# A change to a kernel

A Trainium2 kernel in Tile for eight cores. Each change is traced through the code before it is run; then its result is given, and at the end why.

## The inputs

From the reference program:

~~~python
D_MODEL = 1024
BATCH = 1
SEQ = 512
DEPTH = 1
HEAD_DIM = 64
D_MIX = D_MODEL
D_MIX_A = D_MIX // 2
D_MIX_B = D_MIX - D_MIX_A
N_HEADS_A = D_MIX_A // HEAD_DIM
DIFF_QK_DIM = HEAD_DIM // 2
N_HEADS_B = D_MIX_B // HEAD_DIM
GQA_GROUP = 4
N_KV_B = N_HEADS_B // GQA_GROUP
D_FF = ((8 * D_MODEL // 3 + 127) // 128) * 128
GRID_W = 64
ROPE_THETA = 10000.0
ROPE_AXIS_DIM = HEAD_DIM // 2
N_BUCKETS = 32
MAX_DISTANCE = 128
Q_BLOCK = 128
EPS = 1e-6
COLS_QA = N_HEADS_A * 2 * DIFF_QK_DIM
COLS_KA = N_HEADS_A * 2 * DIFF_QK_DIM
COLS_VA = N_HEADS_A * HEAD_DIM
COLS_QB = N_HEADS_B * HEAD_DIM
COLS_KB = N_KV_B * HEAD_DIM
COLS_VB = N_KV_B * HEAD_DIM
D_IN_PROJ = COLS_QA + COLS_KA + COLS_VA + COLS_QB + COLS_KB + COLS_VB
kernel_name = "hybrid_diffattn_gqa_axialrope_macaron"
_first_inputs = setup_float32
_narrow_inputs = setup_float32
~~~

The reference program's inputs, by name, type and shape, before any split over the cores:

~~~text
x: bfloat16 [1, 512, 1024]
ffn1_norm: bfloat16 [1, 1024]
ffn1_w_gate: bfloat16 [1, 1024, 2816]
ffn1_w_up: bfloat16 [1, 1024, 2816]
ffn1_w_down: bfloat16 [1, 2816, 1024]
mix_norm: bfloat16 [1, 1024]
w_in: bfloat16 [1, 1024, 2304]
lambda_q1: bfloat16 [1, 32]
lambda_k1: bfloat16 [1, 32]
lambda_q2: bfloat16 [1, 32]
lambda_k2: bfloat16 [1, 32]
diff_subln: bfloat16 [1, 64]
q_norm: bfloat16 [1, 64]
k_norm: bfloat16 [1, 64]
rel_bias: bfloat16 [32, 8]
w_out: bfloat16 [1, 1024, 1024]
ffn2_norm: bfloat16 [1, 1024]
ffn2_w_gate: bfloat16 [1, 1024, 2816]
ffn2_w_up: bfloat16 [1, 1024, 2816]
ffn2_w_down: bfloat16 [1, 2816, 1024]
final_norm: bfloat16 [1024]
~~~

## The kernel

This version passes the check below. Parts that the changes do not touch are left out, as marked.

~~~python
import math
from contextlib import ExitStack
import numpy as np
import ml_dtypes
import concourse.bass as bass
from concourse import mybir
F32 = mybir.dt.float32
BF = mybir.dt.bfloat16
HF = mybir.dt.float16
AF = mybir.ActivationFunctionType
OP = mybir.AluOpType
AX = mybir.AxisListType
# ... lines 13 to 24 left out
def _consts():
    bf, hf = ml_dtypes.bfloat16, np.float16
    c = {}
    ident = np.eye(128)
    blk = np.zeros((128, 128))
    blk[:64, :64] = 1
    blk[64:, 64:] = 1
    sel2 = np.zeros((128, 4, 128))
    for R in range(8):
        for q in range(16):
            for h in range(4):
                sel2[R * 16 + q, h, (R // 4) * 64 + q * 4 + h] = 1
    c["cb"] = np.concatenate([blk, ident[::-1]], axis=1).astype(bf)
    c["cs"] = sel2.reshape(128, 512).astype(bf)
    rot = np.zeros((128, 128))
    for i in range(0, 128, 2):
        rot[i + 1, i] = -1.0
        rot[i, i + 1] = 1.0
    pos = np.arange(512)
    inv = 10000.0 ** (-np.arange(0, 32, 2, dtype=np.float32) / 32)
    ang = np.concatenate([(pos // 64)[:, None] * inv, (pos % 64)[:, None] * inv], axis=1)
    ang = np.repeat(ang, 2, axis=1).T
    sel1 = np.zeros((128, 32))
    for R in range(8):
        for q in range(16):
# ... lines 50 to 56 stand in the diff
    large = np.minimum(large, 15)
    bk = np.where(rel > 0, 16, 0) + np.where(n < 8, n, large)
    c["coh"] = (bk[None, :] == np.arange(32)[:, None]).astype(bf)
    c["cpair"] = np.kron(np.eye(32), np.ones((4, 4))).astype(np.float32)
    return c
def kernel(tc, ins, outs):
    with tc.manual_schedule():
        _body(tc, ins, outs)
def _emit_scheduled(ops, free, lat=0.2):
    by = {o["name"]: o for o in ops}
    users = {n: [] for n in by}
    for o in ops:
        for d in o["deps"]:
            users[d].append(o["name"])
    prio = {}
    def rank(n):
        if n not in prio:
            prio[n] = by[n]["dur"] + max((rank(u) + lat for u in users[n]), default=0.0)
        return prio[n]
    for n in by:
        rank(n)
    for n in by:
        prio[n] += by[n]["boost"]
    free = dict(free)
    eng_free, end, left, order, pend = {}, {}, set(by), [], []
    now = 0.0
    while left:
        for t, tag in [p for p in pend if p[0] <= now + 1e-9]:
            free[tag] += 1
            pend.remove((t, tag))
        started = False
        for n in sorted(left, key=lambda n: (-prio[n], n)):
            o = by[n]
            if eng_free.get(o["eng"], 0.0) > now + 1e-9:
                continue
            if any(d not in end or end[d] + (lat if by[d]["eng"] != o["eng"] else 0.05) > now + 1e-9 for d in o["deps"]):
                continue
            if any(free[a] < 1 for a in o["alloc"]):
                continue
            for a in o["alloc"]:
                free[a] -= 1
            end[n] = now + o["dur"]
            eng_free[o["eng"]] = end[n]
            for a in o["free"]:
                pend.append((end[n] + lat, a))
            order.append(n)
            left.remove(n)
# ... lines 104 to 109 stand in the diff
    nc = tc.nc
    out = outs[0]
    V, A, T, G, SP = nc.vector, nc.scalar, nc.tensor, nc.gpsimd, nc.sync
    cst = _consts()
    with ExitStack() as es:
        wp = es.enter_context(tc.sbuf_pool(name="wp", bufs=1))
        sb = es.enter_context(tc.sbuf_pool(name="sb", bufs=1))
        wk = es.enter_context(tc.sbuf_pool(name="wk", bufs=4))
        ps = es.enter_context(tc.psum_pool(name="ps", bufs=1))
        def bank(shape, dtype=F32, name="bank"):
            return ps.tile(shape, dtype, tag="bank", bufs=6, name=name)
        def aux(shape, dtype=F32, name="aux"):
            return ps.tile(shape, dtype, tag="aux", bufs=2, name=name)
# ... lines 123 to 125 left out
        def const(name, dt, eng, after=None):
            arr = cst[name]
            d = nc.inline_tensor(arr, name=name)
            tl = sb.tile(list(arr.shape), dt, name=name)
            i = eng.dma_start(out=tl[:], in_=d[:])
            if after is not None:
                sync_dep(i, after)
            return tl
        A.preload_act_table_set("natural_log_exp_and_others")
        wz = sb.tile([128, 512], BF, name="wz")
        V.memset(wz[:], 0.0)
        grow = sb.tile([24, 128], BF, name="grow")
        G.dma_start(out=grow[0:8, :], in_=ins["ffn1_norm"][0].rearrange("(c p) -> c p", p=128))
        ident = sb.tile([128, 128], BF, name="ident")
        G.memset(ident[:], 0.0)
        G.affine_select(out=ident[:], in_=ident[:], compare_op=OP.not_equal, fill=1.0, base=0,
                        pattern=[[-1, 128]], channel_multiplier=1)
        rb = sb.tile([32, 1], BF, name="rb")
        G.dma_start(out=rb[:], in_=ins["rel_bias"][:, :])
        coh = const("coh", BF, G)
        G.dma_start(out=grow[8:16, :], in_=ins["mix_norm"][0].rearrange("(c p) -> c p", p=128))
        G.dma_start(out=grow[16:24, :], in_=ins["ffn2_norm"][0].rearrange("(c p) -> c p", p=128))
        xt = [sb.tile([128, 1024], BF, name=f"x{t}") for t in range(2)]
        SP.dma_start(out=xt[0][:], in_=ins["x"][0, 0:128, :])
        SP.dma_start(out=xt[1][:], in_=ins["x"][0, 128:256, :])
        wgu1 = wp.tile([128, 8, 1408], BF, name="wgu1", tag="wgu")
        def load_gu(dst, wg, wu, groups, first=None):
            for lo, hi in groups:
                r = slice(lo * 128, hi * 128)
                q = [SP.dma_start(out=dst[:, lo:hi, 0:704], in_=wg[0, r, :].rearrange("(c p) f -> p c f", p=128)),
                     SP.dma_start(out=dst[:, lo:hi, 768:1408], in_=wu[0, r, 0:640].rearrange("(c p) f -> p c f", p=128))]
                if hi == 8:
                    q.append(SP.dma_start(out=dst[:, :, 704:768], in_=wu[0, :, 640:704].rearrange("(c p) f -> p c f", p=128)))
# ... lines 159 to 161 left out
        def load_d(dst, wd):
            SP.dma_start(out=dst[:, 0:5, :], in_=wd[0, 0:640, :].rearrange("(b p) d -> p b d", p=128))
            SP.dma_start(out=dst[64:128, 5, :], in_=wd[0, 640:704, :])
        load_gu(wgu1, ins["ffn1_w_gate"], ins["ffn1_w_up"], ((0, 1), (1, 2), (2, 4), (4, 6), (6, 8)))
        ones = sb.tile([128, 128], BF, name="ones")
        G.memset(ones[:], 1.0)
        wd1 = wp.tile([128, 6, 1024], BF, name="wd1")
        G.memset(wd1[0:64, 5, :], 0.0)
        load_d(wd1, ins["ffn1_w_down"])
        sel1 = const("csel", HF, SP)[:]
        pid = SP.partition_id()
        kvo = SP.snap((pid // 4) * 64)
        ho = SP.snap(pid * 64)
        wi = wp.tile([128, 8, 384], BF, name="wi")
        w_in = ins["w_in"][0]
        for k, off in enumerate([ho, 512 + ho, 1536 + ho, 2048 + kvo, 1024 + ho, 2176 + kvo]):
            SP.dma_start(out=wi[:, :, k * 64:(k + 1) * 64],
                         in_=w_in[:, bass.ds(off, 64)].rearrange("(c p) f -> p c f", p=128))
        epst = sb.tile([128, 2], F32, name="epst")
        G.memset(epst[:, 0:1], EPS)
        G.memset(epst[:, 1:2], EPS / 16)
        ones32 = sb.tile([128, 128], F32, name="ones32")
        G.memset(ones32[:], 1.0)
        e0 = sb.tile([128, 1], F32, name="e0")
        G.memset(e0[:], 1.0 / 128)
        gsf = sb.tile([128, 1], F32, name="gsf")
        G.memset(gsf[64:128], 1.0)
        wd2 = wp.tile([128, 6, 1024], BF, name="wd2")
        G.memset(wd2[0:64, 5, :], 0.0)
        hT = sb.tile([128, 6, 256], HF, name="hT")
        G.memset(hT[0:64, 5, :], 0.0)
        h2 = sb.tile([128, 6, 256], BF, name="h2")
        G.memset(h2[0:64, 5, :], 0.0)
        lamv = sb.tile([128, 4, 32], BF, name="lamv")
        for k, nm in enumerate(["lambda_q1", "lambda_k1", "lambda_q2", "lambda_k2"]):
            G.dma_start(out=lamv[:, k, :], in_=ins[nm][0:1, :].broadcast_to([128, 32]))
        gqk = sb.tile([128, 1], BF, name="gqk")
        G.dma_start(out=gqk[0:64], in_=ins["q_norm"][0].rearrange("(p o) -> p o", o=1))
        G.dma_start(out=gqk[64:128], in_=ins["k_norm"][0].rearrange("(p o) -> p o", o=1))
        gsl = sb.tile([128, 1], BF, name="gsl")
        G.dma_start(out=gsl[0:64], in_=ins["diff_subln"][0].rearrange("(p o) -> p o", o=1))
# ... lines 203 to 212 stand in the diff
        def warm(n, name):
            pw = bank([128, 512], name=name)
            for _ in range(n):
                T.matmul(pw[:], lhsT=wz[:, 0:128], rhs=wz[:], start=True, stop=True, skip_group_check=True)
        warm(6, "pw0")
        ss0 = sb.tile([128, 2], F32, name="ss0")
        junk = sb.tile([128, 1024], BF, name="junk", tag="junk0")
        junkv = sb.tile([128, 1024], BF, name="junkv", tag="junk1")
        A.activation(out=junk[:], in_=xt[0][:], func=AF.Square, accum_out=ss0[:, 0:1])
        xnT = sb.tile([128, 8, 256], HF, name="xnT")
        gT = sb.tile([128, 3, 8], F32, name="gT")
        pT = [bank([128, 4, 256], BF, name=f"pT{k}") for k in range(2)]
        for c in range(8):
            T.transpose(pT[c // 4][:, c % 4, 0:128], xt[0][:, c * 128:(c + 1) * 128], ident[:])
        pg = aux([128, 8], BF, name="pg")
        T.transpose(pg[:], grow[0:8, :], ident[0:8, 0:8])
        g1f = sb.tile([128, 8], F32, name="g1f")
        V.tensor_scalar(out=g1f[:], in0=pg[:], scalar1=1.0 / 16, scalar2=None, op0=OP.mult)
        for c in range(8):
            T.transpose(pT[c // 4][:, c % 4, 128:256], xt[1][:, c * 128:(c + 1) * 128], ident[:])
        for c in range(8):
            if c >= 4:
                A.activation(out=xnT[:, c, :], in_=pT[c // 4][:, c % 4, :], func=AF.Copy, scale=g1f[:, c:c + 1])
            else:
                V.tensor_scalar(out=xnT[:, c, :], in0=pT[c // 4][:, c % 4, :], scalar1=g1f[:, c:c + 1], scalar2=None, op0=OP.mult)
        V.tensor_tensor_reduce(out=junkv[:], in0=xt[1][:], in1=xt[1][:], scale=1.0, scalar=0.0,
                               op0=OP.mult, op1=OP.add, accum_out=ss0[:, 1:2])
        r0 = sb.tile([128, 2], F32, name="r0")
        lnexp(r0[:], ss0[:], 1.0 / 1024)
        A.preload_act_table_set("silu_and_others")
        r16 = sb.tile([128, 2], F32, name="r16")
        V.tensor_scalar(out=r16[:], in0=r0[:], scalar1=16.0, scalar2=None, op0=OP.mult)
        dg = sb.tile([128, 2, 128], F32, name="dg")
        for t in range(2):
            V.tensor_scalar(out=dg[:, t, :], in0=ident[:], scalar1=r16[:, t:t + 1], scalar2=None, op0=OP.mult)
        r128 = sb.tile([128, 2], F32, name="r128")
        V.tensor_scalar(out=r128[:], in0=r0[:], scalar1=128.0, scalar2=None, op0=OP.mult)
        def gu(acc, w, rhs, b, c):
            o = acc[b][:] if b < 5 else acc[b][:]
            if b < 5:
                T.matmul(o[:, 0:256], lhsT=w[:, c, b * 128:(b + 1) * 128], rhs=rhs(c),
                         start=(c == 0), stop=(c == 7), skip_group_check=True)
                T.matmul(o[:, 256:512], lhsT=w[:, c, 768 + b * 128:896 + b * 128], rhs=rhs(c),
                         start=False, stop=(c == 7), skip_group_check=True)
            else:
                T.matmul(o[:, 0:256], lhsT=w[:, c, 640:768], rhs=rhs(c),
                         start=(c == 0), stop=(c == 7), skip_group_check=True)
        def finish(acc, b, rbt, ht, hs):
            lo = 0 if b < 5 else 64
            n = 128 if b < 5 else 64
            tg = wk.tile([128, 256], F32, name="tg", tag="e0")
            V.tensor_tensor(out=tg[lo:128], in0=acc[b][0:n, 0:256], in1=rbt[0:n, :], op=OP.mult)
            s = wk.tile([128, 256], F32, name="sg", tag="e1")
            A.activation(out=s[lo:128], in_=tg[lo:128], func=AF.Silu)
            def second():
                u = acc[b][:, 256:512] if b < 5 else acc[b][64:128, 0:256]
                V.scalar_tensor_tensor(out=ht[lo:128, b, :], in0=s[lo:128], scalar=hs, in1=u, op0=OP.mult, op1=OP.mult)
            return second
        def swiglu(w, rhs, rbt, ht, hs, KO, M, mid):
            acc = [bank([128, 512], name=f"acc{b}") for b in range(6)]
            for c in range(KO):
                for b in range(5):
                    gu(acc, w, rhs, b, c)
                if c == M - 1:
                    mid()
            prev = None
            for b in range(6):
                for c in range(KO if b < 5 else 0, 8):
                    gu(acc, w, rhs, b, c)
                nxt = finish(acc, b, rbt, ht, hs)
                if prev is not None:
                    prev()
                prev = nxt
            prev()
        rb1 = sb.tile([128, 256], F32, name="rb1")
        gmx = sb.tile([128, 8, 1], F32, name="gmx")
        bvec = sb.tile([1, 1024], BF, name="bvec")
# ... lines 290 to 296 stand in the diff
            V.tensor_scalar(out=gmx[:, :, 0], in0=gT[:, 1, :], scalar1=1.0 / 16, scalar2=None, op0=OP.mult)
            prb = aux([128, 256], name="prb")
# ... lines 299 to 304 stand in the diff
                T.matmul(pbs[k][:], lhsT=rb[:], rhs=coh[:, k * 512:(k + 1) * 512], start=True, stop=True)
                A.activation(out=bvec[:, k * 512:(k + 1) * 512], in_=pbs[k][:], func=AF.Copy)
            SP.dma_start(out=bdram[:].rearrange("(o f) -> o f", o=1), in_=bvec[:])
            SP.dma_start(out=bw[:], in_=bass.AP(bdram, 0, [[1, 128], [1, 896]]))
        swiglu(wgu1, lambda c: xnT[:, c, :], rb1, hT, 0.25, 6, 3, mid1)
        A.preload_act_table_set("natural_log_exp_and_others")
        part1 = [[sb.tile([128, 512], HF, name=f"part1_{t}{d}", tag=f"part{t}{d}") for d in range(2)] for t in range(2)]
        rc1 = [[sb.tile([128, 512], HF, name=f"rc1_{t}{d}") for d in range(2)] for t in range(2)]
        hall = [[sb.tile([128, 8, 128], HF, name=f"hall{t}{k}") for k in range(2)] for t in range(2)]
        rall = [sb.tile([128, 8, 32], HF, name=f"rall{t}") for t in range(2)]
        oall = sb.tile([128, 8, 64], BF, name="oall")
# ... lines 316 to 328 left out
        x1p = [bank([128, 8, 2, 16], name=f"x1p{t}") for t in range(2)]
        x1v = [x1p[t][:].rearrange("p c a q -> p c (a q)") for t in range(2)]
        hnT = sb.tile([128, 2, 8, 32], HF, name="hnT")
        sq1 = sb.tile([128, 2, 8, 32], BF, name="sq1")
        x1s = sb.tile([128, 8, 64], F32, name="x1s")
        r1 = sb.tile([128, 2, 32], HF, name="r1")
        r1f = sb.tile([128, 2, 32], F32, name="r1f")
        rnat = sb.tile([128, 512], HF, name="rnat")
        bt = sb.tile([128, 896], F32, name="bt")
        gate = []
        def down1(t, d, bs, pd):
            for b in bs:
                T.matmul(pd[:], lhsT=hT[:, b, t * 128:(t + 1) * 128], rhs=wd1[:, b, d * 512:(d + 1) * 512],
                         start=(b == 0), stop=(b == 5))
        def share1(t, d, pd):
            V.scalar_tensor_tensor(out=part1[t][d][:], in0=pd[:], scalar=r128[:, t:t + 1],
                                   in1=xt[t][:, d * 512:(d + 1) * 512], op0=OP.mult, op1=OP.add)
            send(rc1[t][d], part1[t][d][:], rearrange="R (S q) f -> S (R q) f")
        def gather_x1(t):
            for c in range(8):
                T.matmul(x1p[t][:, c, :, :], lhsT=rc1[t][c // 4][:, (c % 4) * 128:(c % 4 + 1) * 128], rhs=sel1, start=True, stop=True, skip_group_check=True)
            for k in range(2):
                ck = slice(4 * k, 4 * k + 4)
                V.tensor_tensor(out=hnT[:, t, ck], in0=x1v[t][:, ck], in1=gmx[:, ck].broadcast_to([128, 4, 32]), op=OP.mult)
                send(hall[t][k], hnT[:, t, ck].rearrange("p c f -> p (c f)"), repeat="R p f -> S p R f")
            A.activation(out=sq1[:, t], in_=x1v[t], func=AF.Square, scale=1.0 / 16)
        def norm_x1(t):
            pss = aux([128, 32], name="pss1")
            for c in range(8):
                gate.append(T.matmul(pss[:], lhsT=ones, rhs=sq1[:, t, c, :], start=(c == 0), stop=(c == 7)))
            A.activation(out=r1f[:, t], in_=pss[:], func=AF.Ln, bias=epst[:, 1:2], scale=1.0 / 1024)
            A.activation(out=r1[:, t], in_=r1f[:, t], func=AF.Exp, scale=-0.5)
            send(rall[t], r1[:, t], repeat="R p f -> S p R f")
            for a in range(2):
                A.activation(out=x1s[:, :, (2 * a + t) * 16:(2 * a + t + 1) * 16], in_=x1v[t][:, :, a * 16:(a + 1) * 16], func=AF.Copy, scale=0.25)
        def nat_r(t):
            for a in range(2):
                V.tensor_copy(out=rnat[:, (2 * a + t) * 128:(2 * a + t + 1) * 128].rearrange("p (r i) -> p r i", r=8),
                              in_=rall[t][:].rearrange("p r (a i) -> p a r i", a=2)[:, a])
        def proj(p, k, t):
            po = p[:].rearrange("p (a t r i) -> p t a r i", a=2, t=2, r=8)[:, t]
            for c in range(8):
                T.matmul(po, lhsT=wi[:, c, k * 128:(k + 1) * 128],
                         rhs=hall[t][c // 4][:].rearrange("p r (c a i) -> p c a r i", a=2, i=16)[:, c % 4],
                         start=(c == 0), stop=(c == 7), skip_group_check=True)
        for t, d in ((0, 0), (0, 1), (1, 0)):
            pd = bank([128, 512], name="pd1")
            down1(t, d, range(6), pd)
            share1(t, d, pd)
        for h in range(2):
            hs = slice(512 + h * 256, 768 + h * 256)
            pd = bank([128, 256], name="pd1h")
            for b in range(6):
                T.matmul(pd[:], lhsT=hT[:, b, 128:256], rhs=wd1[:, b, hs], start=(b == 0), stop=(b == 5))
            V.scalar_tensor_tensor(out=part1[1][1][:, h * 256:(h + 1) * 256], in0=pd[:], scalar=r128[:, 1:2],
                                   in1=xt[1][:, hs], op0=OP.mult, op1=OP.add)
            if h == 0:
                gather_x1(0)
        send(rc1[1][1], part1[1][1][:], rearrange="R (S q) f -> S (R q) f")
        norm_x1(0)
        lsum = sb.tile([128, 2], F32, name="lsum")
        ljunk = sb.tile([128, 32], F32, name="ljunk")
        for k in range(2):
            V.tensor_tensor_reduce(out=ljunk[:], in0=lamv[:, 2 * k, :], in1=lamv[:, 2 * k + 1, :], scale=1.0, scalar=0.0,
                                   op0=OP.mult, op1=OP.add, accum_out=lsum[:, k:k + 1])
        lexp = sb.tile([128, 2], F32, name="lexp")
        A.activation(out=lexp[:], in_=lsum[:], func=AF.Exp)
# ... lines 396 to 403 stand in the diff
        pB = bank([128, 512], name="pB")
        proj(pA, 0, 0)
        gather_x1(1)
# ... lines 407 to 421 stand in the diff
            sync_dep(i, gate[-1])
        wgu2 = wp.tile([128, 8, 1408], BF, name="wgu2", tag="wgu")
        load_gu(wgu2, ins["ffn2_w_gate"], ins["ffn2_w_up"], ((0, 2), (2, 4), (4, 6), (6, 8)), gate[-1])
        x2z = sb.tile([128, 8, 2, 32, 4], BF, name="x2z")
# ... lines 426 to 451 stand in the diff
            def deco(f):
# ... lines 453 to 628 stand in the diff
        xs = [sb.tile([128, 2, 4, 4, 32], BF, name=f"xs{k}", tag=f"junk{k}") for k in range(2)]
        x2 = sb.tile([128, 8, 64], F32, name="x2")
        sq2 = sb.tile([128, 8, 64], BF, name="sq2")
        for k in range(2):
            for c0 in (4 * k, 4 * k + 2):
              for c in (c0, c0 + 1):
                for r in range(8):
                    gate.append(T.matmul(pYs[c // 2][:, c % 2, :], lhsT=wo[:, r, c * 128:(c + 1) * 128], rhs=oall[:, r, :],
                             start=(r == 0), stop=(r == 7), skip_group_check=True))
                if c == 0:
                    sync_dep(SP.dma_start(out=wd2[:, 0:2, :], in_=ins["ffn2_w_down"][0, 0:256, :].rearrange("(b p) d -> p b d", p=128)), gate[-8])
              for c in (c0, c0 + 1):
                V.scalar_tensor_tensor(out=xs[k][:, :, 0, c % 4, :], in0=pYs[c // 2][:, c % 2, :].rearrange("p (a t) -> p a t", a=2), scalar=gT[:, 2, c:c + 1],
                                       in1=x1g[:, c, :].rearrange("p (a t) -> p a t", a=2), op0=OP.mult, op1=OP.add)
            A.activation(out=xs[k][:, :, 3, :, :], in_=xs[k][:, :, 0, :, :], func=AF.Copy)
            for j in (1, 2):
                V.tensor_copy(out=xs[k][:, :, j, :, :], in_=xs[k][:, :, 0, :, :])
            send(xall[k], xs[k][:].rearrange("p a j c t -> p (a j) (c t)"), rearrange="R p S f -> S p R f")
            ck = slice(4 * k, 4 * k + 4)
            for m in (2 * k, 2 * k + 1):
                V.tensor_tensor(out=x2[:, 2 * m:2 * m + 2, :], in0=pYs[m][:], in1=x1s[:, 2 * m:2 * m + 2, :], op=OP.add)
            A.activation(out=sq2[:, ck, :], in_=x2[:, ck, :], func=AF.Square)
        for t in range(2):
            for a in range(2):
                for h in range(4):
                    G.tensor_copy(out=x2z[:, 2 * h:2 * h + 2, t, a * 16:(a + 1) * 16, h], in_=x2[:, 2 * h:2 * h + 2, (2 * a + t) * 16:(2 * a + t + 1) * 16])
# ... lines 655 to 660 left out
        def mid2():
            pss = aux([128, 64], name="pss2")
            for c in range(8):
                i = T.matmul(pss[:], lhsT=ones, rhs=sq2[:, c, :], start=(c == 0), stop=(c == 7))
            q = [SP.dma_start(out=wd2[64:128, 5, :], in_=ins["ffn2_w_down"][0, 640:704, :]),
                 SP.dma_start(out=wd2[:, 2:5, :], in_=ins["ffn2_w_down"][0, 256:640, :].rearrange("(b p) d -> p b d", p=128)),
                 SP.dma_start(out=gf[:], in_=bass.AP(ins["final_norm"], 0, [[0, 32], [256, 4], [1, 256]]))]
            late.extend([const("cs", BF, SP)[:], const("cpair", F32, SP)])
# ... lines 669 to 671 left out
            lnexp(r2[:], pss[:], 1.0 / 1024)
            A.preload_act_table_set("silu_and_others")
            rs2 = sb.tile([128, 2, 4, 32], F32, name="rs2")
            for j in range(4):
                (V if j % 2 else G).tensor_copy(out=rs2[:, :, j, :], in_=r2[:].rearrange("p (a t) -> p a t", a=2))
            send(rall2, rs2[:].rearrange("p a j t -> p (a j) t"), rearrange="R p S f -> S p R f")
# ... lines 678 to 684 left out
        V.tensor_scalar(out=rcol[:], in0=prc[:], scalar1=0.5, scalar2=None, op0=OP.mult)
# ... lines 686 to 734 left out
~~~

## The check

Each version is built for the chip and then run in the instruction-level simulator with its race detector on. The run must end, and the outputs must be finite and agree with the reference within bounds. A version can fail by a data race, a semaphore race, a deadlock, NaN or inf, wrong values, a read of memory that it has not written, or a refusal by the build. The simulator fills memory that was never written with NaN and refuses most reads of bytes that still belong to an earlier tile. Tile gives a tile its slot at its first write; tiles of one tag take their slots in the order in which the code first writes them, while other ready work may be reordered; a deadlock over slots is found when the kernel is built.

## Change 1, to the kernel above

~~~diff
--- before.py
+++ after.py
@@ -50,7 +50,7 @@
             sel1[R * 16 + q, (R // 4) * 16 + q] = 1
     c["csel"] = sel1.astype(hf)
     c["cf"] = np.concatenate([rot, np.concatenate([np.cos(ang)] * 2), np.concatenate([np.sin(ang)] * 2)], axis=1).astype(hf)
-    rel = np.arange(1024) - 511
+    rel = 511 - np.arange(1024)
     n = np.abs(rel)
     nf = np.maximum(n, 1).astype(np.float32)
     large = 8 + (np.log(nf / np.float32(8)) / np.float32(math.log(16)) * np.float32(8)).astype(np.int32)
@@ -104,6 +104,7 @@
             started = True
         if not started:
             now += 0.01
+            assert now < 100, sorted(left)
     for n in order:
         by[n]["f"]()
 def _body(tc, ins, outs):
@@ -203,10 +204,21 @@
         gf = sb.tile([128, 256], BF, name="gf")
         cb = const("cb", BF, SP)
         blk, flip = cb[:, 0:128], cb[:, 128:256]
+        cf = const("cf", HF, SP)
+        rot, cos, sin = cf[:, 0:128], cf[:, 128:640], cf[:, 640:1152]
+        kz = [sb.tile([128, 512], HF, name=f"kz{m}") for m in range(3)]
+        for m in range(3):
+            G.memset(kz[m][:], 0.0)
+        vb = sb.tile([128, 4, 2, 65], BF, name="vb")
+        G.memset(vb[:], 1.0)
+        e0h = sb.tile([128, 1], HF, name="e0h")
+        G.memset(e0h[:], 1.0 / 128)
         gqf = sb.tile([128, 1], F32, name="gqf")
         G.tensor_scalar(out=gqf[0:64], in0=gqk[0:64], scalar1=0.125, scalar2=None, op0=OP.mult)
         G.tensor_scalar(out=gqf[64:128], in0=gqk[64:128], scalar1=1.0, scalar2=None, op0=OP.mult)
         G.tensor_scalar(out=gsf[0:64], in0=gsl[0:64], scalar1=0.8, scalar2=None, op0=OP.mult)
+        rotg = sb.tile([128, 128], HF, name="rotg")
+        cosg = sb.tile([128, 512], HF, name="cosg")
         def lnexp(outt, ss, scale, eps=0):
             A.activation(out=outt, in_=ss, func=AF.Ln, bias=epst[0:ss.shape[0], eps:eps + 1], scale=scale)
             A.activation(out=outt, in_=outt, func=AF.Exp, scale=-0.5)
@@ -290,7 +302,6 @@
         bdram = nc.dram_tensor("bias_vec", [1024], BF)
         bw = sb.tile([128, 896], BF, name="bw")
         def mid1():
-            bias_vec()
             pg = aux([128, 24], BF, name="pg")
             T.transpose(pg[:], grow[:], ident[0:24, 0:24])
             V.tensor_copy(out=gT[:].rearrange("p k c -> p (k c)"), in_=pg[:])
@@ -299,6 +310,7 @@
             for t in range(2):
                 T.matmul(prb[:, t * 128:(t + 1) * 128], lhsT=ones32[:], rhs=dg[:, t, :], start=True, stop=True, skip_group_check=True)
             V.tensor_copy(out=rb1[:], in_=prb[:])
+            bias_vec()
         def bias_vec():
             pbs = [aux([1, 512], name="pb") for k in range(2)]
             for k in range(2):
@@ -396,8 +408,8 @@
         nlam = sb.tile([128, 1], F32, name="nlam")
         V.tensor_tensor(out=nlam[:], in0=lexp[:, 1:2], in1=lexp[:, 0:1], op=OP.subtract)
         V.tensor_scalar(out=nlam[:], in0=nlam[:], scalar1=-0.2, scalar2=None, op0=OP.add)
-        Dl = sb.tile([128, 128], F32, name="Dl")
-        V.tensor_scalar(out=Dl[:], in0=ident[:], scalar1=nlam[:], scalar2=None, op0=OP.mult)
+        G.tensor_scalar(out=rotg[:], in0=rot, scalar1=gqf[:], scalar2=None, op0=OP.mult)
+        G.tensor_scalar(out=cosg[:], in0=cos, scalar1=gqf[:], scalar2=None, op0=OP.mult)
         warm(2, "pw1")
         pA = bank([128, 512], name="pA")
         pV = bank([128, 512], name="pV")
@@ -407,15 +419,15 @@
         proj(pB, 1, 0)
         norm_x1(1)
         nat_r(0)
-        for lo, hi in ((0, 512), (512, 896)):
+        for lo, hi in ((0, 4), (4, 7)):
             pb = aux([128, 512], name="pbt")
-            T.matmul(pb[:, 0:hi - lo], lhsT=flip, rhs=bw[:, lo:hi], start=True, stop=True)
-            A.activation(out=bt[:, lo:hi], in_=pb[:, 0:hi - lo], func=AF.Copy)
+            for j in range(lo, hi):
+                T.matmul(pb[:, (j - lo) * 128:(j - lo + 1) * 128], lhsT=bw[:, 768 - 128 * j:896 - 128 * j], rhs=flip,
+                         start=True, stop=True, skip_group_check=True)
+            A.activation(out=bt[:, lo * 128:hi * 128], in_=pb[:, 0:(hi - lo) * 128], func=AF.Copy)
         proj(pV, 2, 0)
         nat_r(1)
         proj(pA, 0, 1)
-        cf = const("cf", HF, SP, gate[-1])
-        rot, cos, sin = cf[:, 0:128], cf[:, 128:640], cf[:, 640:1152]
         wo = wp.tile([128, 8, 1024], BF, name="wo")
         for lo in (0, 64):
             i = SP.dma_start(out=wo[lo:lo + 64], in_=ins["w_out"][0, lo * 8:lo * 8 + 512, :].rearrange("(r p) d -> p r d", p=64))
@@ -426,26 +438,26 @@
         G.memset(x2z[:], 0.0)
         x1g = sb.tile([128, 8, 64], F32, name="x1g")
         qk = sb.tile([128, 512], HF, name="qk")
-        kT = sb.tile([64, 512], HF, name="kT")
-        qr = sb.tile([128, 512], F32, name="qr")
+        qr = sb.tile([128, 512], HF, name="qr")
         sqB = sb.tile([128, 512], BF, name="sqB")
+        rcv = sb.tile([128, 4], F32, name="rcv")
         vT = sb.tile([128, 512], BF, name="vT")
-        vb = sb.tile([128, 4, 128], BF, name="vb")
-        rB = sb.tile([128, 512], F32, name="rB")
-        qn = sb.tile([128, 512], HF, name="qn")
+        rB = sb.tile([128, 512], HF, name="rB")
+        rBf = sb.tile([128, 512], F32, name="rBf", tag="junk0")
         t1 = sb.tile([128, 512], HF, name="t1")
         t2 = sb.tile([128, 512], HF, name="t2")
+        t3 = sb.tile([128, 512], HF, name="t3")
         qkB = sb.tile([128, 512], HF, name="qkB")
-        kBT = sb.tile([64, 512], HF, name="kBT")
-        z = sb.tile([128, 4, 3], F32, name="z")
         rz = sb.tile([128, 4, 3], F32, name="rz")
+        c2 = sb.tile([128, 4], F32, name="c2")
         nm = sb.tile([128, 4, 3], F32, name="nm")
         oA = sb.tile([128, 4, 64], F32, name="oA")
+        o1 = sb.tile([128, 4, 64], F32, name="o1")
         osb = sb.tile([128, 4, 128], BF, name="osb")
         osend = sb.tile([128, 8, 4, 16], BF, name="osend")
-        sqA = sb.tile([128, 4, 64], F32, name="sqA")
+        sqA = sb.tile([128, 64], BF, name="sqA")
         ssA = sb.tile([128, 4], F32, name="ssA")
-        rA = sb.tile([128, 4, 1], F32, name="rA")
+        rA = sb.tile([128, 4], F32, name="rA")
         st = {}
         ops = []
         def op(name, eng, dur, deps, alloc=(), free=(), boost=0):
@@ -453,176 +465,186 @@
                 ops.append(dict(name=name, eng=eng, dur=dur, deps=deps, alloc=alloc, free=free, f=f, boost=boost))
                 return f
             return deco
-        @op("pV", "PE", 1.05, [], boost=3)
+        @op("pB", "PE", 1.05, [], boost=7)
+        def _():
+            proj(pB, 1, 1)
+        @op("pV", "PE", 1.05, ["pB"], boost=0)
         def _():
             proj(pV, 2, 1)
-        @op("pB", "PE", 1.05, [], boost=7)
-        def _():
-            proj(pB, 1, 1)
-        @op("qk", "V", 0.6, [], free=("bank",))
-        def _():
-            V.scalar_tensor_tensor(out=qk[:], in0=pA[:], scalar=32 ** -0.25, in1=rnat[:], op0=OP.mult, op1=OP.mult)
-        @op("kT", "V", 0.2, ["qk"])
-        def _():
-            V.tensor_copy(out=kT[:], in_=qk[64:128, :])
-        @op("vT", "V", 0.6, ["pV"], free=("bank",), boost=5)
-        def _():
-            V.tensor_tensor(out=vT[:], in0=pV[:], in1=rnat[:], op=OP.mult)
-        @op("qr", "V", 0.6, ["pB"], free=("bank",), boost=7)
-        def _():
-            V.tensor_tensor(out=qr[:], in0=pB[:], in1=rnat[:], op=OP.mult)
-        @op("sqB", "A", 0.52, ["qr"], boost=7)
-        def _():
-            A.activation(out=sqB[:], in_=qr[:], func=AF.Square)
-        @op("pvt", "PE", 0.3, ["vT"], alloc=("aux",), boost=5)
+        @op("prcv", "PE", 0.15, [], alloc=("aux",))
+        def _():
+            st["prcv"] = aux([128, 4], name="prcv")
+            for g in range(4):
+                T.matmul(st["prcv"][:, g:g + 1], lhsT=rnat[:, g * 128:(g + 1) * 128], rhs=e0h[:], start=True, stop=True, skip_group_check=True)
+        @op("rcv", "V", 0.07, ["prcv"], free=("aux",))
+        def _():
+            V.tensor_copy(out=rcv[:], in_=st["prcv"][:])
+        @op("vT", "A", 0.5, ["pV"], free=("bank",), boost=7)
+        def _():
+            A.activation(out=vT[:], in_=pV[:], func=AF.Copy)
+        @op("pvt", "PE", 0.25, ["vT"], alloc=("aux",))
         def _():
             st["pvt"] = aux([128, 4, 128], BF, name="pvt")
             for g in range(4):
                 T.transpose(st["pvt"][:, g, :], vT[:, g * 128:(g + 1) * 128], ident[:])
-        @op("vb", "A", 0.48, ["pvt"], free=("aux",), boost=5)
-        def _():
-            A.activation(out=vb[:], in_=st["pvt"][:], func=AF.Copy)
+        @op("vb", "A", 0.9, ["pvt", "rcv"], free=("aux",))
+        def _():
+            for g in range(4):
+                A.activation(out=vb[:, g, :, 0:64], in_=st["pvt"][:, g, :].rearrange("p (h v) -> p h v", h=2), func=AF.Copy, scale=rcv[:, g:g + 1])
+        @op("qk", "V", 0.6, [], free=("bank",), boost=20)
+        def _():
+            V.scalar_tensor_tensor(out=qk[:], in0=pA[:], scalar=32 ** -0.25, in1=rnat[:], op0=OP.mult, op1=OP.mult)
+        @op("kz0", "V", 0.2, ["qk"], boost=20)
+        def _():
+            V.tensor_copy(out=kz[0][0:32, :], in_=qk[64:96, :])
+        @op("kz1", "A", 0.5, ["qk"], boost=20)
+        def _():
+            A.activation(out=kz[1][32:64, :], in_=qk[96:128, :], func=AF.Copy)
+        @op("qr", "V", 0.6, ["pB"], free=("bank",), boost=7)
+        def _():
+            V.tensor_tensor(out=qr[:], in0=pB[:], in1=rnat[:], op=OP.mult)
+        @op("sqB", "A", 0.52, ["qr"], boost=7)
+        def _():
+            A.activation(out=sqB[:], in_=qr[:], func=AF.Square)
+        @op("t1", "G", 0.7, ["qr"], boost=7)
+        def _():
+            G.tensor_tensor(out=t1[:], in0=qr[:], in1=cosg[:], op=OP.mult)
+        @op("prot", "PE", 0.27, ["qr"], alloc=("bank",), boost=7)
+        def _():
+            st["prot"] = bank([128, 512], name="prot")
+            T.matmul(st["prot"][:], lhsT=rotg[:], rhs=qr[:], start=True, stop=True)
+        @op("t2", "V", 0.6, ["prot"], free=("bank",), boost=5)
+        def _():
+            V.tensor_tensor(out=t2[:], in0=st["prot"][:], in1=sin, op=OP.mult)
+        @op("t3", "G", 0.7, ["t1", "t2"], boost=7)
+        def _():
+            G.tensor_tensor(out=t3[:], in0=t1[:], in1=t2[:], op=OP.add)
         @op("pssB", "PE", 0.27, ["sqB"], alloc=("bank",), boost=7)
         def _():
             st["pssB"] = bank([128, 512], name="pssB")
             T.matmul(st["pssB"][:], lhsT=blk, rhs=sqB[:], start=True, stop=True)
-        @op("rB", "A", 1.1, ["pssB"], free=("bank",), boost=7)
-        def _():
-            lnexp(rB[:], st["pssB"][:], 1.0 / 64)
-        @op("qn", "V", 0.66, ["rB"], boost=7)
-        def _():
-            V.scalar_tensor_tensor(out=qn[:], in0=qr[:], scalar=gqf[:], in1=rB[:], op0=OP.mult, op1=OP.mult)
-        @op("prot", "PE", 0.27, ["qn"], alloc=("bank",), boost=7)
-        def _():
-            st["prot"] = bank([128, 512], name="prot")
-            T.matmul(st["prot"][:], lhsT=rot, rhs=qn[:], start=True, stop=True)
-        @op("t1", "V", 0.335, ["qn"], boost=7)
-        def _():
-            V.tensor_tensor(out=t1[:], in0=qn[:], in1=cos, op=OP.mult)
-        @op("t2", "V", 0.6, ["prot"], free=("bank",), boost=7)
-        def _():
-            V.tensor_tensor(out=t2[:], in0=st["prot"][:], in1=sin, op=OP.mult)
-        @op("qkB", "V", 0.335, ["t1", "t2"], boost=7)
-        def _():
-            V.tensor_tensor(out=qkB[:], in0=t1[:], in1=t2[:], op=OP.add)
+        @op("rB", "A", 1.1, ["pssB"], free=("bank",), boost=5)
+        def _():
+            A.activation(out=rBf[:], in_=st["pssB"][:], func=AF.Ln, bias=epst[:, 0:1], scale=1.0 / 64)
+            A.activation(out=rB[:], in_=rBf[:], func=AF.Exp, scale=-0.5)
+        @op("qkB", "V", 0.335, ["t3", "rB"], boost=7)
+        def _():
+            V.tensor_tensor(out=qkB[:], in0=t3[:], in1=rB[:], op=OP.mult)
         @op("kBT", "V", 0.2, ["qkB"], boost=7)
         def _():
-            V.tensor_copy(out=kBT[:], in_=qkB[64:128, :])
-        @op("x1g", "G", 3.3, ["sqA"])
+            V.tensor_copy(out=kz[2][0:64, :], in_=qkB[64:128, :])
+        @op("x1g", "G", 3.3, ["t3"])
         def _():
             for c in range(8):
                 G.tensor_scalar(out=x1g[:, c, :], in0=x1s[:, c, :], scalar1=gT[:, 2, c:c + 1], scalar2=None, op0=OP.mult)
+        def av(pO, eT, kb0, h):
+            for kb in range(4):
+                T.matmul(pO, lhsT=eT[:, kb, :], rhs=vb[:, kb, h, :], start=(kb == 0), stop=(kb == 3), skip_group_check=True)
         for g in range(4):
             sl = slice(g * 128, (g + 1) * 128)
-            for m in (1, 0):
-                @op(f"S{g}{m}", "PE", 0.4, ["kT"], alloc=("bank",), boost=2.0 * (3 - g))
+            bA, bB = 2.0 * (3 - g) + 3, 1.0 * (3 - g)
+            for m in (0, 1):
+                @op(f"S{g}{m}", "PE", 0.27, [f"kz{m}"], alloc=("bank",), boost=bA)
                 def _(g=g, m=m, sl=sl):
                     pS = bank([128, 512], name="pS")
-                    T.matmul(pS[:], lhsT=qk[32 * m:32 * m + 32, sl], rhs=kT[32 * m:32 * m + 32, :], start=True, stop=True)
+                    T.matmul(pS[:], lhsT=qk[:, sl], rhs=kz[m][:], start=True, stop=True)
                     st["S", g, m] = pS
-                @op(f"M{g}{m}", "V", 0.61, [f"S{g}{m}"], alloc=("sb",), free=("bank",), boost=2.0 * (3 - g))
+                @op(f"M{g}{m}", "V", 0.61, [f"S{g}{m}"], alloc=("sb",), free=("bank",), boost=bA)
                 def _(g=g, m=m):
                     sbias = wk.tile([128, 512], F32, name="sbias")
                     V.tensor_tensor_reduce(out=sbias[:], in0=st["S", g, m][:], in1=bt[:, 384 - 128 * g:896 - 128 * g], scale=-1.0, scalar=3.0e38,
                                            op0=OP.add, op1=OP.min, accum_out=nm[:, g, m:m + 1])
                     st["b", g, m] = sbias
-                @op(f"E{g}{m}", "A", 0.71, [f"M{g}{m}"], alloc=(f"e{m}",), free=("sb",), boost=2.0 * (3 - g))
+                @op(f"E{g}{m}", "A", 0.53, [f"M{g}{m}"], alloc=(f"e{m}",), free=("sb",), boost=bA)
                 def _(g=g, m=m):
                     e = wk.tile([128, 512], BF, tag=f"e{m}", name="e")
-                    A.activation(out=e[:], in_=st["b", g, m][:], func=AF.Exp, scale=-1.0, bias=nm[:, g, m:m + 1], accum_out=z[:, g, m:m + 1])
+                    A.activation(out=e[:], in_=st["b", g, m][:], func=AF.Exp, scale=-1.0, bias=nm[:, g, m:m + 1])
                     st["e", g, m] = e
-            @op(f"W{g}", "V", 0.1, [f"E{g}1"], boost=2.0 * (3 - g))
-            def _(g=g):
-                V.reciprocal(out=rz[:, g, 1:2], in_=z[:, g, 1:2])
-            @op(f"R{g}", "V", 0.08, [f"E{g}0"], boost=2.0 * (3 - g))
-            def _(g=g):
-                V.reciprocal(out=rz[:, g, 0:1], in_=z[:, g, 0:1])
-            @op(f"D{g}", "V", 0.16, [f"E{g}0", f"W{g}"], alloc=("D",), boost=2.0 * (3 - g))
-            def _(g=g):
-                D = wk.tile([128, 128], BF, name="D")
-                V.tensor_scalar(out=D[:], in0=Dl[:], scalar1=z[:, g, 0:1], scalar2=rz[:, g, 1:2], op0=OP.mult, op1=OP.mult)
-                st["D", g] = D
-            @op(f"TA{g}", "PE", 0.8, [f"D{g}"], alloc=("aux",), free=("e0", "e1", "D"), boost=2.0 * (3 - g))
-            def _(g=g):
-                pE = aux([128, 4, 128], name="pE")
-                for kb in range(4):
-                    ks = slice(kb * 128, (kb + 1) * 128)
-                    T.matmul(pE[:, kb, :], lhsT=st["e", g, 0][:, ks], rhs=ident[:], start=True, stop=False, skip_group_check=True)
-                    T.matmul(pE[:, kb, :], lhsT=st["e", g, 1][:, ks], rhs=st["D", g][:], start=False, stop=True, skip_group_check=True)
-                st["TA", g] = pE
-            @op(f"XA{g}", "A", 0.48, [f"TA{g}"], alloc=("eT",), free=("aux",), boost=2.0 * (3 - g))
-            def _(g=g):
-                eT = wk.tile([128, 4, 128], BF, tag="eT", name="eT")
-                A.activation(out=eT[:], in_=st["TA", g][:], func=AF.Copy)
-                st["XA", g] = eT
-            @op(f"AA{g}", "PE", 0.4, [f"XA{g}", "vb"], alloc=("bank",), free=("eT",), boost=2.0 * (3 - g))
-            def _(g=g):
-                st["AA", g] = av(st["XA", g], 0)
-            @op(f"OA{g}", "A", 0.16, [f"AA{g}", f"R{g}"], free=("bank",), boost=2.0 * (3 - g))
-            def _(g=g):
-                A.activation(out=oA[:, g, :], in_=st["AA", g][:, 0:64], func=AF.Copy, scale=rz[:, g, 0:1])
-            @op(f"SB{g}", "PE", 0.27, ["kBT"], alloc=("bank",), boost=1.0 * (3 - g))
+                @op(f"TA{g}{m}", "PE", 0.25, [f"E{g}{m}"], alloc=("aux",), free=(f"e{m}",), boost=bA)
+                def _(g=g, m=m):
+                    pE = aux([128, 4, 128], BF, name="pE")
+                    for kb in range(4):
+                        T.transpose(pE[:, kb, :], st["e", g, m][:, kb * 128:(kb + 1) * 128], ident[:])
+                    st["TA", g, m] = pE
+                @op(f"XA{g}{m}", "A" if m else "V", 0.48 if m else 0.33, [f"TA{g}{m}"], alloc=(f"eT{m}",), free=("aux",), boost=bA)
+                def _(g=g, m=m):
+                    eT = wk.tile([128, 4, 128], BF, tag=f"eT{m}", name="eT")
+                    if m:
+                        A.activation(out=eT[:], in_=st["TA", g, m][:], func=AF.Copy)
+                    else:
+                        V.tensor_copy(out=eT[:], in_=st["TA", g, m][:])
+                    st["XA", g, m] = eT
+            @op(f"AA{g}", "PE", 0.35, [f"XA{g}0", f"XA{g}1", "vb"], alloc=("bank",), free=("eT0", "eT1"), boost=bA)
+            def _(g=g):
+                pO = bank([128, 2, 65], name="pO")
+                for m in range(2):
+                    av(pO[:, m, :], st["XA", g, m], 0, 0)
+                st["AA", g] = pO
+            @op(f"RA{g}", "V", 0.15, [f"AA{g}"], boost=bA)
+            def _(g=g):
+                V.reciprocal(out=rz[:, g, 0:2], in_=st["AA", g][:, :, 64])
+                V.tensor_scalar(out=c2[:, g:g + 1], in0=rz[:, g, 1:2], scalar1=nlam[:], scalar2=None, op0=OP.mult)
+            @op(f"O1{g}", "A", 0.16, [f"RA{g}"], boost=bA)
+            def _(g=g):
+                A.activation(out=o1[:, g, :], in_=st["AA", g][:, 0, 0:64], func=AF.Copy, scale=rz[:, g, 0:1])
+            @op(f"OA{g}", "V", 0.16, [f"O1{g}"], free=("bank",), boost=bA)
+            def _(g=g):
+                V.scalar_tensor_tensor(out=oA[:, g, :], in0=st["AA", g][:, 1, 0:64], scalar=c2[:, g:g + 1], in1=o1[:, g, :], op0=OP.mult, op1=OP.add)
+            @op(f"QA{g}", "A", 0.3, [f"OA{g}"], boost=bA)
+            def _(g=g):
+                A.activation(out=sqA[:], in_=oA[:, g, :], func=AF.Square, accum_out=ssA[:, g:g + 1])
+            if g % 2:
+                @op(f"rA{g}", "A", 0.2, [f"QA{g}", f"QA{g - 1}"], boost=bA)
+                def _(g=g):
+                    lnexp(rA[:, g - 1:g + 1], ssA[:, g - 1:g + 1], 1.0 / 64)
+            @op(f"nA{g}", "G", 0.25, [f"rA{g | 1}"], boost=bA)
+            def _(g=g):
+                G.tensor_scalar(out=osb[:, g, 0:64], in0=oA[:, g, :], scalar1=rA[:, g:g + 1], scalar2=None, op0=OP.mult)
+            @op(f"SB{g}", "PE", 0.27, ["kBT"], alloc=("bank",), boost=bB)
             def _(g=g, sl=sl):
                 pS = bank([128, 512], name="pS")
-                T.matmul(pS[:], lhsT=wz[:, 0:128], rhs=wz[:], start=True, stop=True, skip_group_check=True)
-                T.matmul(pS[:], lhsT=qkB[0:64, sl], rhs=kBT[:], start=True, stop=True)
+                T.matmul(pS[:], lhsT=qkB[:, sl], rhs=kz[2][:], start=True, stop=True)
                 st["SB", g] = pS
-            @op(f"MB{g}", "V", 0.6, [f"SB{g}"], boost=1.0 * (3 - g))
+            @op(f"MB{g}", "V", 0.6, [f"SB{g}"], free=("bank",), boost=bB)
             def _(g=g):
                 V.tensor_reduce(out=nm[:, g, 2:3], in_=st["SB", g][:], axis=AX.X, op=OP.max, negate=True)
-            @op(f"EB{g}", "A", 0.67, [f"MB{g}"], free=("bank",), boost=1.0 * (3 - g))
-            def _(g=g):
-                e = wk.tile([128, 512], BF, tag="e2", name="e")
-                A.activation(out=e[:], in_=st["SB", g][:], func=AF.Exp, bias=nm[:, g, 2:3], accum_out=z[:, g, 2:3])
-                st["e", g, 2] = e
-            @op(f"RB{g}", "V", 0.08, [f"EB{g}"], boost=1.0 * (3 - g))
-            def _(g=g):
-                V.reciprocal(out=rz[:, g, 2:3], in_=z[:, g, 2:3])
-            @op(f"TB{g}", "PE", 0.27, [f"EB{g}"], alloc=("aux",), boost=1.0 * (3 - g))
-            def _(g=g):
-                pE = aux([128, 4, 128], BF, name="pEb")
+            @op(f"DB{g}", "G", 0.3, [f"MB{g}"], alloc=("D",), boost=bB)
+            def _(g=g):
+                D = wk.tile([128, 1, 128], BF, name="D")
+                G.tensor_scalar(out=D[:, 0, :], in0=ident[:], scalar1=nm[:, g, 2:3], scalar2=None, op0=OP.mult)
+                st["D", g] = D
+            @op(f"TB{g}", "PE", 0.5, [f"DB{g}"], alloc=("bank",), free=("D",), boost=bB)
+            def _(g=g, sl=sl):
+                pE = bank([128, 4, 128], name="pEb")
                 for kb in range(4):
-                    T.transpose(pE[:, kb, :], st["e", g, 2][:, kb * 128:(kb + 1) * 128], ident[:])
+                    T.matmul(pE[:, kb, :], lhsT=kz[2][:, kb * 128:(kb + 1) * 128], rhs=qkB[:, sl], start=True, stop=False, skip_group_check=True)
+                T.matmul(pE[:], lhsT=ones[:], rhs=st["D", g][:].broadcast_to([128, 4, 128]), start=False, stop=True, skip_group_check=True)
                 st["TB", g] = pE
-            @op(f"XB{g}", "V", 0.33, [f"TB{g}"], alloc=("eT",), free=("aux",), boost=1.0 * (3 - g))
-            def _(g=g):
-                eT = wk.tile([128, 4, 128], BF, tag="eT", name="eT")
-                V.tensor_copy(out=eT[:], in_=st["TB", g][:])
+            @op(f"EB{g}", "A", 0.5, [f"TB{g}"], alloc=("eT2",), free=("bank",), boost=bB)
+            def _(g=g):
+                eT = wk.tile([128, 4, 128], BF, tag="eT2", name="eT")
+                A.activation(out=eT[:], in_=st["TB", g][:], func=AF.Exp)
                 st["XB", g] = eT
-            @op(f"AB{g}", "PE", 0.4, [f"XB{g}", "vb"], alloc=("bank",), free=("eT",), boost=1.0 * (3 - g))
-            def _(g=g):
-                st["AB", g] = av(st["XB", g], 64)
-            @op(f"OB{g}", "A", 0.16, [f"AB{g}", f"RB{g}"], free=("bank",), boost=1.0 * (3 - g))
+            @op(f"AB{g}", "PE", 0.2, [f"EB{g}", "vb"], alloc=("bank",), free=("eT2",), boost=bB)
+            def _(g=g):
+                pO = bank([128, 65], name="pO")
+                av(pO[:], st["XB", g], 0, 1)
+                st["AB", g] = pO
+            @op(f"RB{g}", "V", 0.08, [f"AB{g}"], boost=bB)
+            def _(g=g):
+                V.reciprocal(out=rz[:, g, 2:3], in_=st["AB", g][:, 64:65])
+            @op(f"OB{g}", "A", 0.16, [f"RB{g}"], free=("bank",), boost=bB)
             def _(g=g):
                 A.activation(out=osb[:, g, 64:128], in_=st["AB", g][:, 0:64], func=AF.Copy, scale=rz[:, g, 2:3])
-            @op(f"OT{g}", "PE", 0.1, ["nA", f"OB{g}"], alloc=("aux",), boost=1.0 * (3 - g))
+            @op(f"OT{g}", "PE", 0.1, [f"nA{g}", f"OB{g}"], alloc=("aux",), boost=bB)
             def _(g=g):
                 pOT = aux([128, 128], BF, name="pOT")
                 T.transpose(pOT[:], osb[:, g, :], ident[:])
                 st["OT", g] = pOT
-            @op(f"OX{g}", "V", 0.2, [f"OT{g}"], free=("aux",), boost=1.0 * (3 - g))
+            @op(f"OX{g}", "V", 0.2, [f"OT{g}"], free=("aux",), boost=bB)
             def _(g=g):
                 V.tensor_scalar(out=osend[:, :, g, :], in0=st["OT", g][:].rearrange("p (s i) -> p s i", s=8), scalar1=gsf[:], scalar2=None, op0=OP.mult)
-        def av(eT, vo):
-            pO = bank([128, 512], name="pO")
-            if vo:
-                T.matmul(pO[:, 64:512], lhsT=wz[:, 0:128], rhs=wz[:, 0:448], start=True, stop=True, skip_group_check=True)
-            for kb in range(4):
-                T.matmul(pO[:, 0:64], lhsT=eT[:, kb, :], rhs=vb[:, kb, vo:vo + 64], start=(kb == 0), stop=(kb == 3), skip_group_check=True)
-            return pO
-        @op("sqA", "G", 0.68, [f"OA{g}" for g in range(4)])
-        def _():
-            G.tensor_tensor(out=sqA[:], in0=oA[:], in1=oA[:], op=OP.mult)
-        @op("ssA", "V", 0.335, ["sqA"])
-        def _():
-            V.tensor_reduce(out=ssA[:], in_=sqA[:], axis=AX.X, op=OP.add)
-        @op("rA", "A", 0.43, ["ssA"])
-        def _():
-            lnexp(rA[:, :, 0], ssA[:], 1.0 / 64)
-        @op("nA", "V", 0.335, ["rA"])
-        def _():
-            V.tensor_tensor(out=osb[:, :, 0:64], in0=oA[:], in1=rA[:].broadcast_to([128, 4, 64]), op=OP.mult)
-        _emit_scheduled(ops, {"bank": 3, "aux": 2, "sb": 4, "e0": 4, "e1": 4, "D": 4, "eT": 4})
+        _emit_scheduled(ops, {"bank": 3, "aux": 2, "sb": 4, "e0": 4, "e1": 4, "D": 4, "eT0": 4, "eT1": 4, "eT2": 4})
         send(oall, osend[:].rearrange("p s g i -> p s (g i)"), rearrange="R p S f -> S p R f")
         warm(4, "pw3")
         pYs = [bank([128, 2, 64], name=f"pY{k}") for k in range(4)]
~~~

### Trace

1. Hunks in order.
 - `_consts`: `rel = 511 - np.arange(1024)`, which feeds `coh`.
 - `_emit_scheduled`: `assert now < 100`.
 - Setup: `cf` loads earlier; new `kz[0..2]`, `vb` [128,4,2,65], `e0h`, `rotg`, `cosg`.
 - `mid1`: `bias_vec()` moves to the end, tag `aux`.
 - `Dl` goes; `rotg` and `cosg` are written on GpSimd.
 - `bt`: seven 128-column matmuls, with `bw` and `flip` in swapped roles.
 - Tiles: `rBf` on tag `junk0`, `rcv`, `t3`, `o1`, `c2`; `kT`, `kBT`, `z`, `qn` go.
 - Op graph: zero-padded keys, row sums from a ones column, transposed scores for head B in `TB`, tags `eT0/eT1/eT2`.

2. Bias table. Is the reversal consistent? `bw[k,l] = bvec[k+l]`. The new matmul gives `bt[p, 128j+c] = sum_k bw[k, 768-128j+p] * flip[k,c]`, and `flip` picks k = 127-c, so the result is `bvec[895-l+p]` with l = 128j+c. Then rel = 511-895+l-p = l-p-384. The old form was `bvec[127-p+l]` with rel = l-p-384. They are equal. j=0 reads `bw[:,768:896]`, j=3 reads 384:512, j=6 reads 0:128; all are inside 896. Each block is a complete single matmul, so bits cleared by a neighbour's start do no harm.

3. `mid1`. `aux` has two slots. The order is now `pg`, `prb`, `pb`, `pb`. `pg` is released after the copy into `gT`, and `prb` after `V.tensor_copy(out=rb1[:], in_=prb[:])`, both issued before the `pb` writes. `rb` and `coh` were loaded at the start. This closes.

4. Early GpSimd work. `rotg` reads `rot` from `cf`, whose DMA is now issued in setup, and `gqf`, whose two halves are written by `G.tensor_scalar`. All operands are in SBUF. `cosg` is the same. Scaling the rows of `rot` (the contraction side) by gqf gives rot applied to g*qr. `t1` is qr*cos*g. `rB` is constant over each 64-row block, so multiplying by it after the rotation is equivalent. The algebra holds.

5. Head A keys. `kz[m]` is memset to 0 over all 128 rows. `kz0` writes rows 0:32 from `qk[64:96]`; `kz1` writes rows 32:64 from `qk[96:128]`. `S` contracts all 128 rows of `qk` with `kz[m]`, and only rows 32m:32m+32 are nonzero, which hold q of half m. `kz[2][0:64]` takes `qkB[64:128]`, and rows 64:128 stay zero. Nothing unwritten is read.

6. V and row sums. `prcv` is a sum over 128 rows of `rnat` times 1/128, which gives r per token since the rows are copies. `vb` gets `[...,0:64]` scaled by `rcv`, and column 64 keeps 1.0 from the memset. `av` runs kb 0..3 with start at 0 into 65 columns. For `AA`, m=1's start clears the bank's bits after m=0 has stopped accumulating; its data stays. `RA` reads column 64 of both halves. `c2` is nlam divided by z1, and `OA` forms o0/z0 + nlam*o1/z1 with one PSUM input. Legal and right.

7. Schedule counts. Can `_emit_scheduled` starve? `e0`, `e1`, `eT0`, `eT1`, `eT2` and `D` have 4 slots each and four g's, so they never run out. `S` holds a bank until `M`, which needs `sb`; `E` frees `sb` and always has an `e` slot. `pvt` holds one `aux` until `vb`, which needs `prcv`; the other `aux` slot is freed by `XA`, which always has a slot. Bank holders `AA`, `SB`, `TB`, `AB` free theirs without taking another bank. The assert is not reached through starvation.

8. Tag `junk0`: `junk` is 1024*2 = 2048 bytes, `rBf` 512*4 = 2048, `xs0` 2*4*4*32*2 = 2048. First writes come in the order junk, `rBf` (op `rB`), `xs0` (after the scheduled ops). No inversion. Growth elsewhere is a few KiB (the `eT` tags add 8 KiB, `e2` removes 4 KiB).

9. `TB`, g=0. `pE = bank([128, 4, 128])` in F32 is 2048 bytes, one bank. The loop is:
 `T.matmul(pE[:, kb, :], lhsT=kz[2][...], rhs=qkB[:, sl], start=True, stop=False, ...)` for kb 0..3, then
 `T.matmul(pE[:], lhsT=ones[:], rhs=st["D", g][:].broadcast_to(...), start=False, stop=True, ...)`.
 The question is which columns still have their written bits when the last matmul runs. The Trainium skill's PSUM page says a first matmul clears the bits of the whole 2 KiB bank over the written quadrants, not only of its own columns. By hand:
 - kb=0: clears the bank, sets columns 0:128.
 - kb=1: clears the bank, sets 128:256; 0:128 is now clear.
 - kb=2: leaves only 256:384 set.
 - kb=3: leaves only 384:512 set.
 - The ones/D matmul has start=False: it adds on 384:512 and overwrites 0:384.
 So keys 0..383 lose their scores and hold just nm[q] = -max.

10. Is there another reading of start? `gu` starts columns 0:256 at c==0 and writes 256:512 with `start=False` from the first c. That works only if the start on the first half clears the second half's bits too, so the kernel itself relies on bank-wide clearing. The removed `TA` put the accumulate directly after each start on the same columns, so it lost nothing. The new loop does not.

11. Consequence. `EB` takes exp of `pE`: keys 0..383 get exp(-max), the same weight for each, and keys 384..511 get exp(s-max). The maximum came from the correct `SB` scores, so these are finite unless the maximum is a large negative number. `AB` sums numerator and denominator with the same weights, so the row sum is positive and finite. Head B becomes an average in which three quarters of the keys count as score 0. `osb[:, g, 64:128]` is wrong for every g and on every core, then goes through `send` and `w_out` into the output. `skip_group_check=True` means the grouping need not be refused, and the skill says such a mistake raises no error.

12. Other new operands. `D` broadcast is a zero step in a moving operand. `DB`, `nA`, `t1` and `t3` on GpSimd touch SBUF only. Transposes write BF tiles from BF. `sqA` is reused across g on ScalarE alone. `nm` rounded to bf16 would cancel in the normalisation if it reached all columns alike.

13. Weighing. The only fault found is step 9, deterministic on every schedule. Its size is the doubt: head B averages many values, so its share of the output is modest beside the residual and head A, and the bounds are not printed. Forecast: the run ends, the outputs are finite, and the values miss the reference.

Verdict before the run: it gives wrong values (chance of passing: 17 in 100).

### Result

The version produced NaN or inf.

~~~text
concourse.bass_interp.WorkerFailure: Worker process crashed during simulation: 1 (exit code 1), 2 (exit code 1), 3 (exit code 1), 4 (exit code 1), 5 (exit code 1), 6 (exit code 1), 7 (exit code 1), 8 (exit code 1)
Worker 1 raised bass_rust.NonfiniteError: rz_642 has 100 nonfinite elements, 78.125%
(The other workers' errors are in this exception's `raised`, and on stderr.)
~~~

## Trying a fix

Step 9 found the fault. Worker 1's 100 nonfinite elements, 78.125% of 128, fit one `RB` reciprocal into `rz`: the sum was likely zero where large maxima lay among keys 0..383. Only kb=0 may start; `TB` must then add `D` to all four blocks.

~~~diff
--- before.py
+++ after.py
@@ -618,5 +618,5 @@
                 pE = bank([128, 4, 128], name="pEb")
                 for kb in range(4):
-                    T.matmul(pE[:, kb, :], lhsT=kz[2][:, kb * 128:(kb + 1) * 128], rhs=qkB[:, sl], start=True, stop=False, skip_group_check=True)
+                    T.matmul(pE[:, kb, :], lhsT=kz[2][:, kb * 128:(kb + 1) * 128], rhs=qkB[:, sl], start=(kb == 0), stop=False, skip_group_check=True)
                 T.matmul(pE[:], lhsT=ones[:], rhs=st["D", g][:].broadcast_to([128, 4, 128]), start=False, stop=True, skip_group_check=True)
                 st["TB", g] = pE
~~~

The kb=0 matmul clears the bank's bits, the other three overwrite their own clear columns, and the `D` matmul then adds to all 512. The largest weight of each query is then exp of its maximum less the bf16 rounding of that maximum in `D`, which does not underflow here, so the denominator is not zero. No tile, count or slot changes. The remaining risk is a second fault hidden behind the stop, such as values out of bounds from the bf16 `D` or the fp16 `qr` and `rB`, or a later race. Chance of passing: 80 in 100.

The patched version passed the check.

The run confirms that `start=(kb == 0)` cures the stop: the version passes in the simulator, though the patched version was not run on a chip. It gives up nothing of the change: all five matmuls of `TB` stay in place and in order. The run does not show the size of the scores, so the underflow to a zero row sum stays an inference from the nonfinite `rz`. No other printed accumulation has the same slip.

## Why change 1 failed

The rule is in the Trainium skill's PSUM page: a starting matmul clears the written bits of the whole 2 KiB bank over its quadrants, and a matmul without start overwrites where a bit is clear. Before the change each start in `TA` was followed at once by its accumulate on the same columns.

On a chip this does harm: the page reports the lost partial sums as measured on trn2, with no error raised.

The trace in hindsight. Steps 9 and 10 found the cause; step 11 misjudged its effect. It said the results "are finite unless the maximum is a large negative number" and "the row sum is positive and finite". That assumed exp(-max) stays above zero, without checking a large positive maximum.

Subtracting the maximum protects a softmax because the top key contributes exp(0) = 1. Step 9 had already shown that a top key among 0 to 383 loses its score. The next lines should have been followed: `EB` takes exp of -max, `AB` sums it in column 64, and `V.reciprocal(out=rz[:, g, 2:3], ...)` divides by it with no floor. Where exp(-max) underflows to zero, a query whose keys in the last block also score far below its maximum has a zero row sum, and the reciprocal gives inf.

Whether that is reached depends on the query and key gains. With unit gains the scores stay within about 8, where exp(-max) does not underflow, so the zero needs larger gains, and the gains' values are not printed. Step 13's forecast of finite outputs, and its doubt about a modest error, fall with step 11.

To carry over. For each partial sum in PSUM, check that no other start in the same bank and quadrants falls between its first matmul and its last accumulate. When a softmax loses scores after its maximum is taken, check whether the top key's term survives, since otherwise the row sum can underflow to zero.
